# A change to a kernel

A Trainium2 kernel in raw Bass. Each change is traced through the code before it is run; then its result is given, and at the end why.

## The inputs

From the reference program:

~~~python
D_MODEL = 1024
BATCH = 1
SEQ = 256
DEPTH = 1
DEC_BATCH = 8
DEC_SEQ = 1
PAST_LEN = 2048
PAGE_SIZE = 128
N_META = 16
RET_HEADS = 4
RET_DK = 128
RET_DV = 256
RET_QK = RET_HEADS * RET_DK
RET_V = RET_HEADS * RET_DV
CHUNK = 128
LEAD_PAD = (-N_META) % CHUNK
ROPE_BASE = 10000.0
POOL_WINDOWS = (2, 4, 8, 16)
POOL_GROUPS = 4
POOL_GROUP_DIM = D_MODEL // 8
POOL_WIDTH = POOL_GROUPS * POOL_GROUP_DIM
POOL_BUF = max(POOL_WINDOWS) - 1
N_EXPERTS = 32
TOP_K = 4
D_FF = D_MODEL
SWIGLU_LIMIT = 7.0
SWIGLU_ALPHA = 1.702
MOE_BLOCK = 128
EPS = 1e-6
IN_WIDTHS = (RET_QK, RET_QK, RET_V, RET_V, POOL_WIDTH, D_MODEL, D_MODEL)
IN_TOTAL = sum(IN_WIDTHS)
IN_SPLITS = tuple(int(s) for s in np.cumsum(IN_WIDTHS)[:-1])
kernel_name = "gated_retention_pool_moe_step"
_drawn_inputs = setup_inputs
def setup_inputs(seed: int = 0) -> dict:
    key = jax.random.key(seed)
    ks = jax.random.split(key, 24)
    f32 = jnp.float32
    nrm = lambda k, shape, s: jax.random.normal(k, shape, f32) * s
    return {
        "x_prompt": nrm(ks[0], (BATCH, SEQ, D_MODEL), 1.0),
        "x_sample": nrm(ks[1], (DEC_BATCH, DEC_SEQ, D_MODEL), 1.0),
        "state_ret": nrm(ks[2], (DEPTH, DEC_BATCH, RET_HEADS, RET_DK, RET_DV), 0.5),
        "state_pool": nrm(ks[3], (DEPTH, DEC_BATCH, POOL_BUF, POOL_WIDTH), 1.0),
        "meta_tokens": nrm(ks[4], (N_META, D_MODEL), 1.0),
        "norm_mix": 1.0 + nrm(ks[5], (DEPTH, D_MODEL), 0.05),
        "w_in": nrm(ks[6], (DEPTH, D_MODEL, IN_TOTAL), D_MODEL ** -0.5),
        "ret_gn": 1.0 + nrm(ks[7], (DEPTH, RET_V), 0.05),
        "pool_w": nrm(ks[8], (DEPTH, POOL_GROUPS, POOL_GROUP_DIM, POOL_GROUP_DIM), POOL_GROUP_DIM ** -0.5),
        "pool_scale": 1.0 + nrm(ks[9], (DEPTH, POOL_WIDTH), 0.05),
        "w_ret_branch": nrm(ks[10], (DEPTH, RET_V, D_MODEL), RET_V ** -0.5),
        "w_pool_branch": nrm(ks[11], (DEPTH, POOL_WIDTH, D_MODEL), POOL_WIDTH ** -0.5),
        "w_out": nrm(ks[12], (DEPTH, D_MODEL, D_MODEL), D_MODEL ** -0.5),
        "norm_ffn": 1.0 + nrm(ks[13], (DEPTH, D_MODEL), 0.05),
        "w_router": nrm(ks[14], (DEPTH, D_MODEL, N_EXPERTS), D_MODEL ** -0.5),
        "b_router": nrm(ks[15], (DEPTH, N_EXPERTS), 0.01),
        "w_gate_up": nrm(ks[16], (DEPTH, N_EXPERTS, D_MODEL, 2 * D_FF), D_MODEL ** -0.5),
        "b_gate_up": nrm(ks[17], (DEPTH, N_EXPERTS, 2 * D_FF), 0.02),
        "w_down": nrm(ks[18], (DEPTH, N_EXPERTS, D_FF, D_MODEL), D_FF ** -0.5),
        "b_down": nrm(ks[19], (DEPTH, N_EXPERTS, D_MODEL), 0.02),
        "norm_final": 1.0 + nrm(ks[20], (D_MODEL,), 0.05),
    }
def setup_inputs(seed=0):
    import zlib
    import numpy as np
    out = dict(_drawn_inputs(seed))
    spreads = {}
    factors = {'b_gate_up': 5.648, 'b_down': 6.54}
    for name, (base, spread) in spreads.items():
        noise = np.random.default_rng([zlib.crc32(name.encode()), seed]).standard_normal(out[name].shape)
        drawn = base * np.exp(spread * noise) if base else spread * noise
        out[name] = __import__('jax').numpy.asarray(drawn.astype(out[name].dtype))
    for name, factor in factors.items():
        out[name] = (out[name] * factor).astype(out[name].dtype)
    return out
~~~

## The kernel

This version passes the check below. Parts that the changes do not touch are left out, as marked.

~~~python
from contextlib import ExitStack
import numpy as np
import concourse.bass as bass
from concourse import mybir
F32 = mybir.dt.float32
F32R = mybir.dt.float32r
I32 = mybir.dt.int32
U32 = mybir.dt.uint32
ALU = mybir.AluOpType
ACT = mybir.ActivationFunctionType
AX = mybir.AxisListType
P = 128
D = 1024
KD = D // P
NPR, NS, NM = 256, 8, 16
NT = NPR + NS
NA = NT + NM
H, DK, DV = 4, 128, 256
PG = 4
WINDOWS = (2, 4, 8, 16)
PBUF = 15
NE = 32
TOPK = 4
CAP = 64
NPASS = -(-NT // CAP)
NPAIR = NE // 2
# ... lines 27 to 33 left out
KC = KD // 2
# ... lines 35 to 41 left out
GATHERS = NPAIR + 1
# ... lines 43 to 45 left out
T_POOL, T_YB, T_YA, T_OUT, T_END = 44, 48, 56, 64, 72
AUX_BANKS = {}
# ... lines 48 to 73 left out
    last = 0
# ... lines 75 to 81 left out
C_PB = N_IN // 2
# ... lines 83 to 132 left out
def build(nc, ins, outs):
# ... lines 134 to 136 left out
    with ExitStack() as ctx:
        def sem(name):
            return ctx.enter_context(nc.semaphore(name))
        mixer_only = ExitStack()
        def sb(name, n, dt=F32, where=ctx):
            return where.enter_context(nc.sbuf_tensor(name, [P, n], dt))
# ... lines 143 to 165 left out
        consts = sb("consts", N_CONST)
        def const(name):
            o, w = CONST[name]
            return consts[:, o:o + w]
# ... lines 170 to 182 stand in the diff
        sumsq, rms, rstd = small[:, 40:44], small[:, 44:47], small[:, 48:51]
        top = small[:, 56:80].rearrange("p (t j) -> p t j", t=3)
        neg_top = small[:, 80:83]
        gate_sum, gate_rec = small[:, 84:87], small[:, 88:91]
        most = small[0:1, 92:93]
# ... lines 188 to 193 stand in the diff
        route = sb("route", 5 * 3 * NE).rearrange("p (a t e) -> p a t e", a=5, t=3)
        logits, expd, chosen, gates, gates_s = (route[:, a] for a in range(5))
# ... lines 196 to 202 stand in the diff
        gate_a = qk[:, 0:KD * NT].rearrange("p (k t) -> p k t", k=KD)
        vk = msb("vk", 2 * D + 2 * H * DK + DV + 2 * DK)
        tok = vk[:, 0:3 * D].rearrange("p (t d) -> p t d", t=3)
        v_tok = vk[:, 0:2 * D].rearrange("p (t v) -> p t v", t=2)
        k_tok = vk[:, 2 * D:2 * D + 2 * H * DK].rearrange("p (t d) -> p t d", t=2)
# ... lines 208 to 216 left out
        pooled = msb("pooled", PG * NT).rearrange("p (g t) -> p g t", g=PG)
        rs = msb("rs", 2 * H * DV)
        rows = rs[:, 0:D]
        ret_s = rs.rearrange("p (s h v) -> p s h v", s=2, h=H)
        sc = msb("sc", 2 * H * P)
# ... lines 222 to 243 stand in the diff
        g_b = sb("g_b", NT)
        hot_T = sb("hot_T", NT, F32R)
        slot_gate = sb("slot_gate", 4)[:, 0:1]
        out_sq = sb("out_sq", D)
        y_squares = (h_raw[:, 0], h_raw[:, 1], out_sq)
# ... lines 249 to 256 stand in the diff
        x_in = [sem(f"x_in{t}") for t in range(3)]
        ident_in, consts_in, rows_in, hist_in, misc_in, final_in = (
            sem(n) for n in ("ident_in", "consts_in", "rows_in", "hist_in", "misc_in", "final_in"))
        wmix_in = [sem(f"wmix_in{s}") for s in range(MIX_SLOTS)]
        state_in = [sem(f"state_in{s}") for s in range(4)]
        state_out = [sem(f"state_out{s}") for s in range(4)]
        expert_in = [sem(f"expert_in{s}") for s in range(RING)]
        stored, y_out = sem("stored"), sem("y_out")
        cleared, sq_done, rms_done, rstd_ready, rstd_turned, rstd_row_ready = (
            sem(n) for n in ("cleared", "sq_done", "rms_done", "rstd_ready", "rstd_turned", "rstd_row_ready"))
        params_turned, params_ready, x_turned, u_ready, kept = (
            sem(n) for n in ("params_turned", "params_ready", "x_turned", "u_ready", "kept"))
        tile_done, act_took, dve_took = sem("tile_done"), sem("act_took"), sem("dve_took")
        aux_done, aux_took, roped = sem("aux_done"), sem("aux_took"), sem("roped")
        pooled_ready, k_only_ready, k_meta_ready, few_cleared = (
            sem(n) for n in ("pooled_ready", "k_only_ready", "k_meta_ready", "few_cleared"))
# ... lines 273 to 279 stand in the diff
        dve_step, act_step, pool_step = sem("dve_step"), sem("act_step"), sem("pool_step")
        used, half_done = sem("used"), sem("half_done")
        one_hot_ready, pair_hot_ready, gated_ready, gathered, x_ready = (
            sem(n) for n in ("one_hot_ready", "pair_hot_ready", "gated_ready", "gathered", "x_ready"))
        raw_ready, hidden_turned, hidden_took, silu_ready, act_ready = (
# ... lines 285 to 291 stand in the diff
        bias_in = sem("bias_in")
        ffn_in, b_gu_in, gates_ready = (sem(n) for n in ("ffn_in", "b_gu_in", "gates_ready"))
        y_full, y_sq, y_summed, y_weighted, y_rms, y_rstd, y_ready, y_s_ready = (
            sem(n) for n in ("y_full", "y_sq", "y_summed", "y_weighted", "y_rms", "y_rstd", "y_ready", "y_s_ready"))
        class Steps:
# ... lines 297 to 302 left out
            def wait(self):
                self.eng.wait_ge(self.s, self.n + self.base)
        def wait_taken(eng, n):
            if n < T_YB:
                eng.wait_ge(act_took, n + 1)
            else:
                eng.wait_ge(dve_took, n - T_YB + 1)
        TILES = ((0, P), (P, P), (2 * P, NS))
# ... lines 311 to 340 left out
        def _(sp):
# ... lines 342 to 401 left out
            for t in range(2):
                sp.wait_ge(y_ready, t + 1)
                sp.dma_start(y_prompt[0, t * P:(t + 1) * P, :], normed[:, t, :]).then_inc(y_out, 16)
# ... lines 405 to 407 left out
            for s in range(4):
                sp.wait_ge(state_out[s], 32)
        @block.gpsimd
# ... lines 411 to 416 stand in the diff
            nc.gpsimd.memset(k_few[:, :], 0.0).then_inc(few_cleared, 1)
            nc.gpsimd.memset(q_only[:, :, :, :], 0.0).then_inc(few_cleared, 1)
            pool.wait_ge(wmix_in[0], 16)
# ... lines 420 to 425 left out
            pool.dma_start(pool_w, ins["pool_w"].rearrange("l g c e -> c (l g) e")).then_inc(misc_in, 16)
            pool.dma_start(w_router, ins["w_router"].rearrange("l (k p) e -> p (l k) e", p=P)).then_inc(misc_in, 16)
            pool.dma_start(b_router[:, :], ins["b_router"].broadcast_to([P, NE])).then_inc(misc_in, 16)
            pool.dma_start(pool_sample[0, :, 0:PBUF - 1, :], state_pool[0, :, 1:PBUF, :]).then_inc(stored, 16)
            def only_k(b):
                if b >= 2:
                    pool.wait_ge(aux_done, AUX_AT[("outer", b - 2)] + 1)
                nc.gpsimd.tensor_scalar(k_only[:, b % 2], k_few, const("of_row")[:, b:b + 1], None,
                                        ALU.mult).then_inc(k_only_ready, 1)
            pool.wait_ge(consts_in, 16)
            pool.wait_ge(aux_took, AUX_AT[("k", 3)] + 1)
            nc.gpsimd.tensor_scalar(k_meta, k_few, const("meta_dec"), None, ALU.mult).then_inc(k_meta_ready, 1)
# ... lines 438 to 440 left out
            for g, w in enumerate(WINDOWS):
                pool.wait_ge(act_took, P0 + g + 1)
                src, lag = p_ext[:, g], 1
                for i in range(g + 1):
# ... lines 445 to 447 left out
                    step.wait()
# ... lines 449 to 451 left out
                step(nc.gpsimd.tensor_tensor(hist_sum[:, g], hist_sum[:, g], p_s[:, g], ALU.add))
                step.wait()
                step(nc.gpsimd.tensor_scalar(hist_sum[:, g], hist_sum[:, g], 1.0 / w, None, ALU.mult))
                step(nc.gpsimd.tensor_tensor(pooled[:, g, 0:NPR], src[:, NM:n], p_ext[:, g, NM:n], ALU.subtract))
# ... lines 456 to 461 stand in the diff
                pool.wait_ge(aux_took, AUX_AT[("outer", b)] + 1)
                pool.dma_start(ret_sample[0, b].rearrange("h d v -> d h v"), state_s[:, b % 4]).then_inc(
                    state_out[b % 4], 16)
# ... lines 465 to 470 left out
                    pool.dma_start(state_s[:, s], state_ret[0, s + 4].rearrange("h d v -> d h v")).then_inc(
                        state_in[s], 16)
            pool.dma_start(ret_prompt[0, 0].rearrange("h d v -> d h v"), ret_s[:, 0]).then_inc(ret_out, 16)
# ... lines 474 to 484 stand in the diff
        @block.tensor
        def _(pe):
            mm = pe.matmul
            def aux(a):
# ... lines 489 to 491 left out
                kind, bank = a[0], AUX_BANKS[a][0]
                if kind == "v":
                    j = a[1]
                    pe.wait_ge(act_took, V0 + j + 1)
# ... lines 496 to 534 left out
                elif kind == "o":
                    c = a[1]
                    before = ("s_meta",) if c == 0 else ("s_next", 0)
# ... lines 538 to 558 left out
                elif kind == "z":
                    j = a[1]
                    for t in range(2):
                        last = pe.transpose(banks(bank)[:, t * P:(t + 1) * P], normed[:, t, j * P:(j + 1) * P], ident)
                last.then_inc(aux_done, 1)
            def read_state(b):
                pe.wait_ge(aux_took, AUX_AT[("outer", b)] + 1)
                for h in range(H):
# ... lines 567 to 572 stand in the diff
                for k in range(KD):
                    last = pe.transpose(psum[:, k, t * P:(t + 1) * P], tok[:, t, k * P:(k + 1) * P], ident)
                    if t == 2:
# ... lines 576 to 578 left out
            pe.transpose(psum[:, 1, 0:28], rows[0:28, 0:P], ident[0:28, 0:28]).then_inc(params_turned, 1)
            pe.wait_ge(rstd_ready, 1)
# ... lines 581 to 584 left out
            for n in range(T_END):
# ... lines 586 to 588 left out
                if n < N_IN:
# ... lines 590 to 592 left out
                    x, nk = u_T, KD
                elif n < T_YB:
                    width, nk = NT, 1
# ... lines 596 to 601 left out
                elif n < T_YA:
                    d = n - T_YB
                    i, cols, x, width, nk = C_PB + d // 4, (d % 4) * P, pooled, NT, PG
                    w = unit(8 + i % MIX_SLOTS).rearrange("p (k n) -> p k n", k=PG)
                    if d == 0:
                        pe.wait_ge(act_took, T_YB)
                else:
                    d = n - (T_YA if n < T_OUT else T_OUT)
                    i = (C_RET if n < T_OUT else C_OUT) + d // 2
                    cols, width, nk = (d % 2) * P, NT, KD
# ... lines 612 to 615 left out
                    if n == T_OUT:
                        pe.wait_ge(dve_took, T_OUT - T_YB)
# ... lines 618 to 620 left out
                if n == 1:
                    pe.wait_ge(params_ready, 1)
                    pe.wait_ge(kept, KD)
                for k in range(nk):
# ... lines 625 to 667 stand in the diff
                for i, n in order[2 * half:2 * half + 2]:
                    x = x_T[:, 2 * k + i, 1 - j]
                    gate, up = (slot(s)[:, i * UNIT + a + n * 512:i * UNIT + a + (n + 1) * 512] for a in (0, D))
                    first, final = k == 0 and i == 0, k == KC - 1 and i == 1
                    mm(psum[0:CAP, 2 * j + n], x, gate, start=first, stop=final)
# ... lines 673 to 691 left out
            def turn_hidden(r, p, j):
                for m in range(KD):
                    if m % 4 == 0:
                        pe.wait_ge(raw_ready, 2 * NE * r + 4 * p + 2 * j + 1 + m // 4)
                    f0 = m // 2 * 2 * P + m % 2
# ... lines 697 to 722 stand in the diff
                for t, (c0, n) in enumerate(TILES):
                    last = pe.transpose(psum[0:NE, 3, c0:c0 + n], gates[0:n, t], ident[0:n, 0:n])
                last.then_inc(gates_turned, 1)
            def turn_gated(r, p, bank):
# ... lines 727 to 730 left out
            def scatter(r, s, tiles, bias=False):
                for d in tiles:
                    if d >= 2:
                        pe.wait_ge(y_added, ADDS * r + KD * s + d)
                    o, c = psum[:, 6 + d % 2, 0:NT], slice(d * P, (d + 1) * P)
                    if bias:
                        mm(o, b_dn[0:NE, c], g_b[0:NE, :], start=True, stop=True).then_inc(scattered, 1)
                    else:
                        mm(o, out_hi[:, c], hot_T[:, :], start=True, stop=False)
                        mm(o, out_lo[:, c], hot_T[:, :], start=False, stop=True).then_inc(scattered, 1)
            def turn_y(t):
                c0, n = TILES[t]
                for d in range(KD):
                    mm(y_tok(t)[0:n, d * P:(d + 1) * P], y_T[:, d, c0:c0 + n], ident, start=d % 4 == 0, stop=False)
            def top_up(n, t):
                c0, rows_n = TILES[t]
                o, c = y_tok(t)[0:rows_n, n * 512:(n + 1) * 512], slice(n * 512, (n + 1) * 512)
                mm(o, hot_T[:, c0:c0 + rows_n], out_hi[:, c], start=False, stop=False)
                return mm(o, hot_T[:, c0:c0 + rows_n], out_lo[:, c], start=False, stop=True)
            def load_passes():
                pe.wait_ge(passes_ready, 1)
# ... lines 752 to 769 stand in the diff
                for c in range(KC, 2 * KC):
                    if c == KC + 1:
                        pe.wait_ge(bias_in, 16)
                        pe.wait_ge(hidden_took, NE * r + 1)
                    for half in range(2):
# ... lines 775 to 778 left out
                with pe.Fori(1, NPAIR) as p:
                    for c in range(KC):
# ... lines 781 to 784 left out
                        if c == 0:
                            pe.wait_ge(y_added, ADDS * r + KD * p + 1)
# ... lines 787 to 834 left out
        def _(act_e):
            step = Steps(act_e, act_step)
            A = nc.scalar.activation
# ... lines 838 to 851 left out
            for n in range(T_YB):
                act_e.wait_ge(tile_done, n + 1)
                ps = psum[:, n % 3]
# ... lines 855 to 880 left out
                else:
                    g = n - T_POOL
                    last = A(pooled[:, g], ps[:, 0:NT], ACT.Copy, scale=pool_scale[:, g:g + 1])
                last.then_inc(act_took, 1)
                if n in ROOT_AFTER:
                    i = ROOT_AFTER[n]
                    heads = 1 if i == 2 else H
# ... lines 888 to 923 stand in the diff
                act_e.wait_ge(used, last + 1)
                nc.scalar.copy(h_raw[:, j, 512:D], psum[:, 2 * j + 1]).then_inc(raw_ready, 1)
            def silu(r, p, j):
                act_e.wait_ge(gate_clipped, NE * r + 2 * p + j + 1)
                A(hs[:, :, :], hg[:, :, :], ACT.Silu, scale=ALPHA).then_inc(silu_ready, 1)
            def take_gates(r, p, bank):
                act_e.wait_ge(gated_turned, NPAIR * r + p + 1)
                A(g_T[:, :], psum[:, bank, 0:NT], ACT.Copy, accum_out=slot_gate).then_inc(g_T_ready, 1)
            def take_down(r, p, last):
                act_e.wait_ge(down_half, NPAIR * r + p + 1)
                act_e.wait_ge(g_T_ready, NPAIR * r + p + 1)
                A(out_hi[:, 0:512], psum[:, 4], ACT.Copy, scale=slot_gate).then_inc(out_ready, 1)
                act_e.wait_ge(used, last + 1)
                A(out_hi[:, 512:D], psum[:, 5], ACT.Copy, scale=slot_gate).then_inc(out_ready, 1)
            def load_passes():
# ... lines 939 to 951 stand in the diff
                take_hidden(r, 0, 1, chunk_number(r, None, 2 * KC - 1))
                silu(r, 0, 1)
# ... lines 954 to 971 left out
            for i, (n, t) in enumerate(Y_HALVES):
# ... lines 973 to 975 left out
                A(y_squares[t][0:rows_n, c], y_tok(t)[0:rows_n, c], ACT.Square,
                  accum_out=y_sums[0:rows_n, 3 * n + t:3 * n + t + 1]).then_inc(y_sq, 1)
# ... lines 978 to 984 left out
        def _(dve):
            V = nc.vector
            step = Steps(dve, dve_step)
            def aux(a):
                i = AUX_AT[a]
                dve.wait_ge(aux_done, i + 1)
                kind, bank = a[0], AUX_BANKS[a][0]
                ps = banks(bank)
# ... lines 993 to 1074 left out
            for n in range(T_OUT):
                if K0 <= n < P0:
# ... lines 1077 to 1087 left out
                    else:
# ... lines 1089 to 1093 left out
                        V.tensor_tensor(q_T[:, h], x[:, 0:NT], y[:, 0:NT], ALU.add).then_inc(roped, 1)
                        if h == H - 1:
                            dve.wait_ge(roped, 8)
                elif T_YB <= n < T_YA:
                    d = n - T_YB
                    dve.wait_ge(tile_done, n + 1)
                    dve.wait_ge(act_took, N_IN)
                    V.tensor_tensor(gate_b[:, d], psum[:, n % 3, 0:NT], gate_b[:, d], ALU.mult).then_inc(dve_took, 1)
                elif T_YA <= n:
                    d = n - T_YA
                    dve.wait_ge(tile_done, n + 1)
                    if d == 0:
                        dve.wait_ge(dve_took, T_YA - T_YB)
                    step(V.tensor_tensor(gate_a[:, d], psum[:, n % 3, 0:NT], gate_a[:, d], ALU.mult))
                    step.wait()
                    V.tensor_tensor(gate_a[:, d], gate_a[:, d], gate_b[:, d], ALU.add).then_inc(dve_took, 1)
                for a in AUX_AFTER[n]:
                    aux(a)
# ... lines 1112 to 1174 stand in the diff
            step.wait()
            step(V.tensor_reduce(gate_sum, gates[:, :, :], AX.X, ALU.add))
            step.wait()
            step(V.tensor_scalar(gate_sum, gate_sum, 1e-30, None, ALU.max))
            step.wait()
            step(V.reciprocal(gate_rec, gate_sum))
            step.wait()
            V.tensor_tensor(gates[:, :, :], gates[:, :, :],
                            gate_rec.rearrange("p (t a) -> p t a", a=1).broadcast_to([P, 3, NE]),
                            ALU.mult).then_inc(gates_ready, 1)
# ... lines 1185 to 1191 stand in the diff
            step(V.tensor_reduce(passes_f, beyond, AX.X, ALU.add))
            step.wait()
            V.tensor_copy(passes_i[0:1, 0:1], passes_f).then_inc(passes_ready, 1)
            def bias(e, m0):
                return b_gu[:, bass.ds(e, 1), m0:m0 + KD].rearrange("p a (m c) -> p (a m) c", c=1).broadcast_to(
                    [P, KD, CAP])
            def choose(r, g):
                dve.wait_ge(gathered, 2 * GATHERS * r + 2 * g)
                same_place(one_hot, 2 * g).then_inc(one_hot_ready, 1)
            def take_down(r, p):
                for n in range(2):
                    c = slice(n * 512, (n + 1) * 512)
                    dve.wait_ge(out_ready, 2 * NPAIR * r + 2 * p + 1 + n)
                    V.scalar_tensor_tensor(out_lo[:, c], psum[:, 4 + n], slot_gate, out_hi[:, c].bitcast(F32), ALU.mult,
                                           ALU.subtract).then_inc(out_split, 1)
# ... lines 1207 to 1214 left out
            def before_silu(r, p, j):
# ... lines 1216 to 1218 left out
                V.tensor_tensor(hg, turned[:, :, 0], bias(e, 0), ALU.add).then_inc(gate_biased, 1)
                V.tensor_tensor(hu, turned[:, :, 1], bias(e, KD), ALU.add).then_inc(hidden_took, 1)
# ... lines 1221 to 1224 left out
            def after_silu(r, p, j):
# ... lines 1226 to 1228 left out
                V.scalar_tensor_tensor(act_T[:, j], hu, 1.0, hs, ALU.add, ALU.mult).then_inc(act_ready, 1)
            def add_scattered(r, n):
                for d in range(KD):
                    dve.wait_ge(scattered, ADDS * r + KD * n + d + 1)
                    V.tensor_tensor(y_T[:, d], y_T[:, d], psum[:, 6 + d % 2, 0:NT], ALU.add).then_inc(y_added, 1)
            def load_passes():
                dve.wait_ge(passes_ready, 1)
# ... lines 1236 to 1246 stand in the diff
                dve.wait_ge(gates_turned, r + 1)
                V.memset(gates[:, :, :], 0.0).then_inc(gates_ready, 1)
                before_silu(r, 0, 1)
# ... lines 1250 to 1266 left out
            with dve.If(passes > 1):
                with dve.Fori(0, NPASS - 1) as past:
                    r = past + 1
                    with dve.If(passes > r):
# ... lines 1271 to 1277 stand in the diff
            for i, (n, t) in enumerate(Y_HALVES):
                rows_n = TILES[t][1]
                c = slice(n * 512, (n + 1) * 512)
                dve.wait_ge(y_sq, i + 1)
                if i == 5:
                    V.tensor_tensor(y_sum, y_sums[:, 0:3], y_sums[:, 3:6], ALU.add).then_inc(y_summed, 1)
                V.tensor_tensor(normed[0:rows_n, t, c], y_tok(t)[0:rows_n, c], w_final[0:rows_n, c], ALU.mult).then_inc(
                    y_weighted, 1)
            dve.wait_ge(y_rms, 1)
            V.reciprocal(rstd, rms).then_inc(y_rstd, 1)
            dve.wait_ge(y_weighted, 6)
            dve.wait_ge(y_rstd, 1)
            for t in range(2):
                V.tensor_scalar(normed[:, t], normed[:, t], rstd[:, t:t + 1], None, ALU.mult).then_inc(y_ready, 1)
# ... lines 1292 to 1307 left out
~~~

## The check

Each version is built for the chip and then run in the instruction-level simulator with its race detector on. The run must end, and the outputs must be finite and agree with the reference within bounds. A version can fail by a data race, a semaphore race, a deadlock, NaN or inf, wrong values, a read of memory that it has not written, or a refusal by the build. The simulator fills memory that was never written with NaN and refuses most reads of bytes that still belong to an earlier tile.

## Change 1, to the kernel above

~~~diff
--- before.py
+++ after.py
@@ -170,13 +170,11 @@
         ident, ones = const("ident"), const("ones")
         z_T = sb("z_T", KD * NT).rearrange("p (k t) -> p k t", k=KD)
         y_T = z_T
-        with ExitStack() as twice:
-            normed_lo = sb("normed_lo", 3 * D, F32R, twice).rearrange("p (t d) -> p t d", t=3)
         normed = sb("normed", 3 * D).rearrange("p (t d) -> p t d", t=3)
         params = sb("params", 28 + 16 * NE)
         norm_mix, gn_w, pool_scale, norm_ffn = (params[:, a:b] for a, b in ((0, 8), (8, 16), (16, 20), (20, 28)))
         b_gu = params[:, 28:28 + 16 * NE].rearrange("p (e m) -> p e m", e=NE)
-        small = sb("small", 128)
+        small = sb("small", 152)
         stats = small[:, 0:24].rearrange("p (h s) -> p h s", h=H)
         moments = small[:, 24:32].rearrange("p (h s) -> p h s", h=H)
         spread = small[:, 32:36]
@@ -188,6 +186,7 @@
         beyond = small[0:1, 96:104]
         passes_f = small[0:1, 104:105]
         y_sums, y_sum = small[:, 112:118], small[:, 118:121]
+        square_sums = small[:, 128:152].rearrange("p (t d) -> p t d", t=3)
         top_i = sb("top_i", 24, U32).rearrange("p (t j) -> p t j", t=3)
         top_f = sb("top_f", 24).rearrange("p (t j) -> p t j", t=3)
         passes_i = sb("passes_i", 4, I32)
@@ -196,7 +195,6 @@
         place = sb("place", 3 * (NE + 2)).rearrange("p (t e) -> p t e", t=3)
         x_kept = msb("x_kept", KD * NA).rearrange("p (k t) -> p k t", k=KD)
         u_T = msb("u_T", KD * NA).rearrange("p (k t) -> p k t", k=KD)
-        xn_T = u_T[:, :, 0:NT]
         qk = msb("qk", H * NT + H * NA)
         q_T = qk[:, 0:H * NT].rearrange("p (h t) -> p h t", h=H)
         k_T = qk[:, H * NT:].rearrange("p (h t) -> p h t", h=H)
@@ -222,22 +220,21 @@
         scores = sc.rearrange("p (c h i) -> p c h i", c=2, h=H)
         qd_all = msb("qd", 2 * H * P)
         qd = qd_all.rearrange("p (c h i) -> p c h i", c=2, h=H)
-        match = qd_all[:, 0:3 * TOPK * NE].rearrange("p (a e) -> p a e", e=NE)
+        match = qd_all[:, 0:3 * TOPK * NE].rearrange("p (t j e) -> p t j e", t=3, j=TOPK)
         pool_w = msb("pool_w", PG * P).rearrange("p (g e) -> p g e", g=PG)
         w_router = msb("w_router", KD * NE).rearrange("p (k e) -> p k e", k=KD)
         b_router = msb("b_router", NE)
         squares = qk[:, D:2 * D]
-        z_sq = rs[:, 0:D]
+        y_sq_out = rs[:, 0:D].rearrange("p (s c) -> p s c", c=P)
         w_ffn = rs[:, D:2 * D]
         mixer_only.close()
         x_T = sb("x_T", KD * P).rearrange("p (k j c) -> p k j c", k=KD, j=2)
         act_T = sb("act_T", 2 * KD * CAP).rearrange("p (j k c) -> p j k c", j=2, k=KD)
         h_raw = sb("h_raw", 2 * D).rearrange("p (j f) -> p j f", j=2)
         hg, hu, hs = (sb(n, KD * CAP).rearrange("p (m c) -> p m c", m=KD) for n in ("hg", "hu", "hs"))
-        normed_hi = sb("normed_hi", 3 * D, F32R).rearrange("p (t d) -> p t d", t=3)
         out_hi, out_lo = sb("out_hi", D, F32R), sb("out_lo", D, F32R)
-        one_hot = sb("one_hot", 3 * P, F32R).rearrange("p (t j c) -> p t j c", t=3, j=2)
-        pair_hot, gated = (sb(n, 3 * P).rearrange("p (t j c) -> p t j c", t=3, j=2) for n in ("pair_hot", "gated"))
+        one_hot, pair_hot, gated = (sb(n, 3 * P).rearrange("p (t j c) -> p t j c", t=3, j=2)
+                                    for n in ("one_hot", "pair_hot", "gated"))
         w_final = sb("w_final", D)
         b_dn = sb("b_dn", D)
         g_T = sb("g_T", NT)
@@ -249,8 +246,6 @@
         psum = ctx.enter_context(nc.psum_tensor("psum", [P, 8, 512], F32))
         def banks(a, n=1):
             return psum[:, a:a + n].rearrange("p b c -> p (b c)")
-        def h_tok(t):
-            return banks((4, 6)[t], 2)
         def y_tok(t):
             return banks((0, 2, 6)[t], 2)
         Y_HALVES = [(n, t) for n in range(2) for t in (2, 0, 1)]
@@ -273,7 +268,9 @@
         outer_read, o_s_ready, ret_out = sem("outer_read"), sem("o_s_ready"), sem("ret_out")
         spread_ready, spread_rooted = sem("spread_ready"), sem("spread_rooted")
         zeroed = sem("zeroed")
-        h_turned, xn_ready = sem("h_turned"), sem("xn_ready")
+        y_block_turned, y_squared, y_block_took, squares_summed, xn_ready, router_ready, totals_done = (
+            sem(n) for n in ("y_block_turned", "y_squared", "y_block_took", "squares_summed", "xn_ready", "router_ready",
+                             "totals_done"))
         logits_done, neg_ready, exp_ready, chosen_ready, placed, passes_ready, place_ready = (
             sem(n) for n in ("logits_done", "neg_ready", "exp_ready", "chosen_ready", "placed", "passes_ready",
                              "place_ready"))
@@ -285,7 +282,6 @@
             sem(n) for n in ("raw_ready", "hidden_turned", "hidden_took", "silu_ready", "act_ready"))
         gate_biased, gate_clipped, up_clipped = sem("gate_biased"), sem("gate_clipped"), sem("up_clipped")
         down_half, out_ready, out_split, hot_ready = (sem(n) for n in ("down_half", "out_ready", "out_split", "hot_ready"))
-        normed_split, normed_rest = sem("normed_split"), sem("normed_rest")
         gates_turned, g_T_ready, g_b_ready, scattered, y_added = (
             sem(n) for n in ("gates_turned", "g_T_ready", "g_b_ready", "scattered", "y_added"))
         gated_turned = sem("gated_turned")
@@ -411,6 +407,7 @@
         def _(pool):
             step = Steps(pool, pool_step)
             nc.gpsimd.memset(small[:, 0:4], 1.0).then_inc(cleared, 1)
+            nc.gpsimd.memset(square_sums[:, :, :], 0.0).then_inc(zeroed, 1)
             nc.gpsimd.memset(y_sums, 0.0).then_inc(zeroed, 1)
             nc.gpsimd.memset(tok[:, 2, :], 0.0).then_inc(cleared, 1)
             nc.gpsimd.memset(place[:, :, :], FAR).then_inc(zeroed, 1)
@@ -456,6 +453,10 @@
                 step.wait()
                 nc.gpsimd.tensor_tensor(pooled[:, g, NPR:NT], hist_sum[:, g], p_s[:, g],
                                         ALU.subtract).then_inc(pooled_ready, 1)
+            pool.wait_ge(params_ready, 1)
+            pool.wait_ge(misc_in, 3 * 16)
+            nc.gpsimd.tensor_tensor(w_router, w_router, norm_ffn.rearrange("p (k e) -> p k e", e=1).broadcast_to(
+                [P, KD, NE]), ALU.mult).then_inc(router_ready, 1)
             pool.wait_ge(aux_took, AUX_AT[("o", 1)] + 1)
             pool.dma_start(w_ffn, ins["norm_ffn"].broadcast_to([P, D])).then_inc(ffn_in, 16)
             for b in range(NS):
@@ -474,11 +475,11 @@
             pool.dma_start(pool_prompt[0, 0], p_rows[0:PBUF, :]).then_inc(stored, 16)
             pool.dma_start(pool_sample[0, :, PBUF - 1, :], p_rows[32:32 + NS, :]).then_inc(stored, 16)
             nc.gpsimd.memset(route[:, :, :, :], 0.0).then_inc(zeroed, 1)
-            nc.gpsimd.memset(top_f[:, :, :], float(NE)).then_inc(zeroed, 1)
+            nc.gpsimd.memset(top_i[:, :, :], NE).then_inc(zeroed, 1)
             pool.wait_ge(aux_done, AUX_AT[("z_s",)] + 1)
             nc.gpsimd.memset(normed[:, 2, :], 0.0).then_inc(zeroed, 1)
             pool.wait_ge(chosen_ready, 1)
-            pool.wait_ge(xn_ready, 4)
+            pool.wait_ge(xn_ready, 3)
             pool.dma_start(b_dn[0:NE, :], ins["b_down"].rearrange("l e d -> (l e) d")).then_inc(bias_in, 16)
             pool.dma_start(w_final[:, :], ins["norm_final"].rearrange("(a d) -> a d", a=1).broadcast_to([P, D])).then_inc(
                 final_in, 16)
@@ -567,6 +568,19 @@
                     last = mm(psum[32 * h:32 * h + 32, 3, 0:DV], q_only[:, h, b], state_s[:, b % 4, h], start=b == 0,
                               stop=b == NS - 1)
                 last.then_inc(outer_read, 1)
+            def turn_y_block(d):
+                pe.wait_ge(dve_took, T_OUT + d - T_YB + 1)
+                if d >= 2:
+                    pe.wait_ge(y_block_took, d - 1)
+                for t, (c0, n) in enumerate(TILES):
+                    last = pe.transpose(psum[0:n, 4 + d % 2, t * P:(t + 1) * P], y_T[:, d, c0:c0 + n], ident)
+                last.then_inc(y_block_turned, 1)
+                for t in (0, 2, 1):
+                    c0, n = TILES[t]
+                    last = mm(psum[0:n, 3, t * NE:(t + 1) * NE], y_T[:, d, c0:c0 + n], w_router[:, d],
+                              start=d == 0 and t == 0, stop=d == KD - 1 and t == 1)
+                if d == KD - 1:
+                    last.then_inc(logits_done, 1)
             pe.wait_ge(ident_in, 16)
             for t in range(3):
                 pe.wait_ge(x_in[t], 32 if t == 2 else 16)
@@ -625,43 +639,32 @@
                     if n == 0:
                         pe.wait_ge(u_ready, k + 1)
                     last = mm(o[:, 0:width], w[:, k, cols:cols + P], x[:, k, 0:width], start=k == 0, stop=k == nk - 1)
+                    if n > T_OUT and k == nk // 2 - 1:
+                        if n == T_OUT + 1:
+                            pe.wait_ge(router_ready, 1)
+                        turn_y_block(n - T_OUT - 1)
                 last.then_inc(tile_done, 1)
                 for a in AUX_AFTER[n]:
                     aux(a)
                 if 25 <= n < 25 + NS:
                     read_state(n - 25)
-            for t, (c0, n) in enumerate(TILES):
-                bank = (4, 6, 3)[t]
-                if t == 0:
-                    wait_taken(pe, T_END - 1)
-                    pe.wait_ge(consts_in, 16)
-                for d in range(KD):
-                    o = banks(bank, 2)[0:n, d * P:(d + 1) * P] if t < 2 else psum[0:n, 3 if d < 4 else 0,
-                                                                                 (d % 4) * P:(d % 4 + 1) * P]
-                    last = pe.transpose(o, y_T[:, d, c0:c0 + n], ident)
-                last.then_inc(h_turned, 1)
-            pe.wait_ge(act_took, T_YB + T_END - T_OUT)
-            for t, (c0, n) in enumerate(TILES):
-                for k in range(KD):
-                    last = mm(psum[0:n, 1, t * NE:(t + 1) * NE], xn_T[:, k, c0:c0 + n], w_router[:, k],
-                              start=k == 0, stop=k == KD - 1)
-            last.then_inc(logits_done, 1)
+            turn_y_block(KD - 1)
             pe.wait_ge(chosen_ready, 1)
             before = const("before")
-            for t, (_, n) in enumerate(TILES):
-                for s in range(t):
-                    mm(psum[0:n, 2, t * NE:(t + 1) * NE], ones[:, 0:n], chosen[:, s], start=s == 0, stop=False)
-                mm(psum[0:n, 2, t * NE:(t + 1) * NE], before[0:n, 0:n], chosen[0:n, t], start=t == 0, stop=True)
-            for t, (_, n) in enumerate(TILES):
-                last = mm(psum[:, 2, 3 * NE:4 * NE], ones[0:n, :], chosen[0:n, t], start=t == 0, stop=t == 2)
-            last.then_inc(placed, 1)
+            mm(psum[:, 6, 0:3 * NE], before, chosen.rearrange("p t e -> p (t e)"), start=True, stop=False)
+            mm(psum[:, 6, NE:3 * NE].rearrange("p (t e) -> p t e", t=2), ones, chosen[:, 0:1].broadcast_to([P, 2, NE]),
+               start=False, stop=False)
+            mm(psum[:, 6, 2 * NE:3 * NE], ones, chosen[:, 1], start=False, stop=True).then_inc(placed, 1)
+            for t in range(3):
+                last = mm(psum[:, 2, 0:NE], ones, chosen[:, t], start=t == 0, stop=t == 2)
+            last.then_inc(totals_done, 1)
             def use_gate_up(r, p, c, j, half):
                 k = BODY[c][2] if p is not None else HEAD[c][2]
                 e = 2 * (0 if p is None else p) + j
                 s = chunk_slot(p, c)
                 if half == 0:
-                    if k == 0:
-                        pe.wait_ge(x_ready, 2 * GATHERS * r + e + 2 + j)
+                    if k % 2 == 0:
+                        pe.wait_ge(x_ready, 2 * GATHERS * r + e + 1 + j + k // 2)
                     pe.wait_ge(expert_in[s], chunk_there(r, p, c))
                 order = [(i, n) for n in range(2) for i in range(2)] if k == KC - 1 else [(i, n) for i in range(2)
                                                                                           for n in range(2)]
@@ -697,26 +700,16 @@
                     last = pe.transpose(psum[:, 6 + m // 4, (m % 4) * P:(m % 4 + 1) * P],
                                         h_raw[:, j, f0:f0 - m % 2 + 2 * P:2], ident)
                 last.then_inc(hidden_turned, 1)
-            def gather_first():
-                pe.wait_ge(one_hot_ready, 1)
-                for half in range(2):
-                    for k in range(4 * half, 4 * half + 4):
-                        d0 = k // 2 * 2 * P + k % 2
-                        for t in range(3):
-                            last = mm(psum[:, half, (k % 4) * P:(k % 4 + 1) * P],
-                                      normed[:, t, d0:d0 - k % 2 + 2 * P:2],
-                                      one_hot[:, t].rearrange("p j c -> p (j c)").bitcast(F32), start=t == 0, stop=t == 2)
-                    last.then_inc(gathered, 1)
             def gather(r, g, half, bank):
+                first = CAP if isinstance(g, int) and g == 0 else 0
                 if half == 0:
                     pe.wait_ge(one_hot_ready, GATHERS * r + g + 1)
                 for k in range(4 * half, 4 * half + 4):
                     d0 = k // 2 * 2 * P + k % 2
                     for t in range(3):
-                        hot = one_hot[:, t].rearrange("p j c -> p (j c)")
-                        o = psum[:, bank + half, (k % 4) * P:(k % 4 + 1) * P]
-                        mm(o, normed_hi[:, t, d0:d0 - k % 2 + 2 * P:2], hot, start=t == 0, stop=False)
-                        last = mm(o, normed_lo[:, t, d0:d0 - k % 2 + 2 * P:2], hot, start=False, stop=t == 2)
+                        last = mm(psum[:, bank + half, (k % 4) * P + first:(k % 4 + 1) * P],
+                                  normed[:, t, d0:d0 - k % 2 + 2 * P:2],
+                                  one_hot[:, t].rearrange("p j c -> p (j c)")[:, first:], start=t == 0, stop=t == 2)
                 last.then_inc(gathered, 1)
             def turn_gates(r):
                 pe.wait_ge(gates_ready, r + 1)
@@ -752,18 +745,16 @@
                 return pe.value_load(passes_i[0:1, 0:1], min_val=1, max_val=NPASS)
             def one_pass(r, known=None):
                 if known is None:
-                    gather_first()
-                else:
-                    gather(r, 0, 0, 0)
-                    gather(r, 0, 1, 0)
+                    pe.wait_ge(xn_ready, 3)
+                gather(r, 0, 0, 0)
+                gather(r, 0, 1, 0)
                 for c in range(KC):
                     for half in range(2):
                         use_gate_up(r, None, c, 0, half)
-                    if c == 0:
+                    if c == 2:
                         turn_gates(r)
                 pe.wait_ge(y_added, ADDS * r + 1)
                 turn_hidden(r, 0, 0)
-                pe.wait_ge(normed_rest, 3)
                 gather(r, 1, 0, 0)
                 gather(r, 1, 1, 0)
                 pe.wait_ge(g_b_ready, r + 1)
@@ -888,36 +879,37 @@
                     act_e.wait_ge(spread_ready, i + 1)
                     A(spread[:, 0:heads], moments[:, 0:heads, 1], ACT.Sqrt, bias=const("eps")[:, 0:1]).then_inc(
                         spread_rooted, 1)
-            for n in range(T_OUT, T_END):
-                act_e.wait_ge(dve_took, n - T_YB + 1)
-                A(xn_T[:, n - T_OUT], y_T[:, n - T_OUT], ACT.Copy, scale=norm_ffn[:, n - T_OUT:n - T_OUT + 1]).then_inc(
-                    act_took, 1)
+            A(small[:, 1:2], small[:, 0:1], ACT.Sqrt)
             act_e.wait_ge(ret_out, 16)
-            for t, (_, n) in enumerate(TILES):
-                act_e.wait_ge(h_turned, t + 1)
-                if t:
-                    act_e.wait_ge(sq_done, 3 + t)
-                if t < 2:
-                    A(z_sq[0:n], h_tok(t), ACT.Square, accum_out=sumsq[0:n, t:t + 1]).then_inc(sq_done, 1)
-                else:
-                    A(z_sq[0:n, 0:512], psum[0:n, 3], ACT.Square, accum_out=sumsq[0:n, 2:3]).then_inc(sq_done, 1)
-                    A(z_sq[0:n, 512:], psum[0:n, 0], ACT.Square, accum_out=sumsq[0:n, 3:4]).then_inc(sq_done, 1)
-            act_e.wait_ge(sq_done, 7)
-            A(sumsq[0:NS, 2:3], sumsq[0:NS, 2:3], ACT.Identity, bias=sumsq[0:NS, 3:4]).then_inc(sq_done, 1)
-            act_e.wait_ge(sq_done, 8)
-            for t, (_, n) in enumerate(TILES):
-                A(rms[0:n, t:t + 1], sumsq[0:n, t:t + 1], ACT.Sqrt, bias=const("eps")[0:n, 0:1], scale=1.0 / D).then_inc(
-                    rms_done, 1)
-            act_e.wait_ge(neg_ready, 1)
-            act_e.wait_ge(zeroed, 5)
-            for t, (_, n) in enumerate(TILES):
-                A(expd[0:n, t], logits[0:n, t], ACT.Exp, bias=neg_top[0:n, t:t + 1]).then_inc(exp_ready, 1)
-            A(sumsq[0:1, 0:1], sumsq[0:1, 0:1], ACT.Silu).then_inc(out_split, 1)
+            for d in range(KD):
+                act_e.wait_ge(y_block_turned, d + 1)
+                for t, (_, n) in enumerate(TILES):
+                    if 3 * d + t >= 8:
+                        act_e.wait_ge(y_squared, 3 * d + t - 7)
+                    A(y_sq_out[0:n, (3 * d + t) % 8], psum[0:n, 4 + d % 2, t * P:(t + 1) * P], ACT.Square,
+                      accum_out=square_sums[0:n, t, d:d + 1]).then_inc(y_squared, 1)
+            act_e.wait_ge(squares_summed, 1)
+            A(rms, sumsq[:, 0:3], ACT.Sqrt, bias=const("eps")[:, 0:1], scale=1.0 / D).then_inc(rms_done, 1)
+            act_e.wait_ge(y_block_took, KD)
+            act_e.wait_ge(rstd_ready, 2)
+            for t in range(3):
+                A(normed[:, t], normed[:, t], ACT.Copy, scale=rstd[:, t:t + 1]).then_inc(xn_ready, 1)
             def take_x(r, g, bank):
                 for half in range(2):
                     act_e.wait_ge(gathered, 2 * GATHERS * r + 2 * g + 1 + half)
                     nc.scalar.copy(x_T[:, 4 * half:4 * half + 4].rearrange("p k j c -> p (k j c)"),
                                    psum[:, bank + half]).then_inc(x_ready, 1)
+            def take_first_x(r):
+                for half in range(2):
+                    act_e.wait_ge(gathered, 2 * GATHERS * r + 1 + half)
+                    nc.scalar.copy(x_T[:, 4 * half:4 * half + 4, 1], psum[:, half].rearrange(
+                        "p (k j c) -> p k j c", k=4, j=2)[:, :, 1]).then_inc(x_ready, 1)
+            def exponents():
+                act_e.wait_ge(neg_ready, 1)
+                act_e.wait_ge(zeroed, 6)
+                for t, (_, n) in enumerate(TILES):
+                    A(expd[0:n, t], logits[0:n, t], ACT.Exp, bias=neg_top[0:n, t:t + 1]).then_inc(exp_ready, 1)
+                A(sumsq[0:1, 0:1], sumsq[0:1, 0:1], ACT.Silu).then_inc(out_split, 1)
             def take_hidden(r, p, j, last):
                 act_e.wait_ge(half_done, NE * r + 2 * p + j + 1)
                 nc.scalar.copy(h_raw[:, j, 0:512], psum[:, 2 * j]).then_inc(raw_ready, 1)
@@ -939,13 +931,11 @@
                 act_e.wait_ge(passes_ready, 1)
                 return act_e.value_load(passes_i[0:1, 0:1], min_val=1, max_val=NPASS)
             def one_pass(r, known=None):
-                take_x(r, 0, 0)
+                take_first_x(r)
+                if known is None:
+                    exponents()
                 act_e.wait_ge(gates_turned, r + 1)
                 nc.scalar.copy(g_b[0:NE, :], psum[0:NE, 3, 0:NT]).then_inc(g_b_ready, 1)
-                if known is None:
-                    act_e.wait_ge(xn_ready, 4)
-                    for t in range(3):
-                        nc.scalar.copy(normed_hi[:, t], normed[:, t]).then_inc(normed_split, 1)
                 take_hidden(r, 0, 0, chunk_number(r, None, KC - 1))
                 silu(r, 0, 0)
                 take_x(r, 1, 0)
@@ -1112,63 +1102,67 @@
                 if n == 33:
                     dve.wait_ge(outer_read, NS)
                     group_norm(2, psum[:, 3, 0:DV], 1).then_inc(o_s_ready, 1)
+            def take_y_block(d):
+                dve.wait_ge(y_squared, 3 * d + 3)
+                ps, c = psum[:, 4 + d % 2], slice(d * P, (d + 1) * P)
+                V.tensor_tensor(normed[:, 0:2, c], ps[:, 0:2 * P].rearrange("p (t c) -> p t c", t=2),
+                                w_ffn[:, c].rearrange("p (t c) -> p t c", t=1).broadcast_to([P, 2, P]), ALU.mult)
+                V.tensor_tensor(normed[0:NS, 2, c], ps[0:NS, 2 * P:3 * P], w_ffn[0:NS, c], ALU.mult).then_inc(
+                    y_block_took, 1)
             for n in range(T_OUT, T_END):
+                d = n - T_OUT
                 dve.wait_ge(tile_done, n + 1)
-                V.tensor_tensor(y_T[:, n - T_OUT], psum[:, n % 3, 0:NT], x_kept[:, n - T_OUT, 0:NT], ALU.add).then_inc(
-                    dve_took, 1)
-            dve.wait_ge(rms_done, 4)
+                V.tensor_tensor(y_T[:, d], psum[:, n % 3, 0:NT], x_kept[:, d, 0:NT], ALU.add).then_inc(dve_took, 1)
+                if d == 1:
+                    dve.wait_ge(ffn_in, 16)
+                    dve.wait_ge(zeroed, 6)
+                if d >= 1:
+                    take_y_block(d - 1)
+            dve.wait_ge(y_squared, 3 * KD)
+            V.tensor_reduce(sumsq[:, 0:3], square_sums[:, :, :], AX.X, ALU.add).then_inc(squares_summed, 1)
+            take_y_block(KD - 1)
+            dve.wait_ge(rms_done, 2)
+            V.reciprocal(rstd, rms).then_inc(rstd_ready, 1)
+            dve.wait_ge(rstd_ready, 2)
+            dve.wait_ge(logits_done, 1)
             for t, (_, n) in enumerate(TILES):
-                step(V.reciprocal(rstd[0:n, t:t + 1], rms[0:n, t:t + 1]))
-            step.wait()
-            dve.wait_ge(logits_done, 1)
-            dve.wait_ge(zeroed, 5)
-            for t, (_, n) in enumerate(TILES):
-                step(V.scalar_tensor_tensor(logits[0:n, t], psum[0:n, 1, t * NE:(t + 1) * NE], rstd[0:n, t:t + 1],
+                step(V.scalar_tensor_tensor(logits[0:n, t], psum[0:n, 3, t * NE:(t + 1) * NE], rstd[0:n, t:t + 1],
                                             b_router[0:n, :], ALU.mult, ALU.add))
             step.wait()
             for t, (_, n) in enumerate(TILES):
                 step(V.max(top[0:n, t], logits[0:n, t]))
             step.wait()
             for t, (_, n) in enumerate(TILES):
-                last = V.tensor_scalar(neg_top[0:n, t:t + 1], top[0:n, t, 0:1], -1.0, None, ALU.mult)
-            last.then_inc(neg_ready, 1)
-            for t, (_, n) in enumerate(TILES):
                 step(V.max_index(top_i[0:n, t], top[0:n, t], logits[0:n, t]))
             step.wait()
-            for t, (_, n) in enumerate(TILES):
-                step(V.tensor_copy(top_f[0:n, t], top_i[0:n, t]))
-            step.wait()
-            for t in range(3):
-                step(V.tensor_tensor(match[:, 4 * t:4 * t + 4],
-                                     const("experts").rearrange("p (a e) -> p a e", a=1).broadcast_to([P, TOPK, NE]),
-                                     top_f[:, t, 0:TOPK].rearrange("p (j a) -> p j a", a=1).broadcast_to(
-                                         [P, TOPK, NE]), ALU.is_equal))
-            step.wait()
-            for t in range(3):
-                last = V.tensor_reduce(chosen[:, t], match[:, 4 * t:4 * t + 4].rearrange("p j e -> p e j"), AX.X,
-                                       ALU.add)
-                if t == 2:
-                    last.then_inc(chosen_ready, 1)
+            step(V.tensor_copy(top_f[:, :, :], top_i[:, :, :]))
+            step.wait()
+            step(V.tensor_tensor(match,
+                                 const("experts").rearrange("p (t j e) -> p t j e", t=1, j=1).broadcast_to(
+                                     [P, 3, TOPK, NE]),
+                                 top_f[:, :, 0:TOPK].rearrange("p t (j e) -> p t j e", e=1).broadcast_to(
+                                     [P, 3, TOPK, NE]), ALU.is_equal))
+            step.wait()
+            V.tensor_reduce(chosen[:, :, :], match.rearrange("p t j e -> p t e j"), AX.X, ALU.add).then_inc(
+                chosen_ready, 1)
             dve.wait_ge(chosen_ready, 1)
             step(V.tensor_scalar(place[:, :, 1:NE + 1], chosen[:, :, :], -FAR, FAR, ALU.mult, ALU.add))
-            dve.wait_ge(ffn_in, 16)
-            for t, (_, n) in enumerate(TILES):
-                parts = [(h_tok(t), slice(0, D))] if t < 2 else [(psum[:, 3], slice(0, 512)), (psum[:, 0], slice(512, D))]
-                for h, c in parts:
-                    V.scalar_tensor_tensor(normed[0:n, t, c], h[0:n], rstd[0:n, t:t + 1], w_ffn[0:n, c], ALU.mult,
-                                           ALU.mult).then_inc(xn_ready, 1)
             step.wait()
             dve.wait_ge(placed, 1)
-            step(V.tensor_tensor(place[:, 0:2, 1:NE + 1], place[:, 0:2, 1:NE + 1],
-                                 psum[:, 2, 0:2 * NE].rearrange("p (t e) -> p t e", t=2), ALU.add))
-            step(V.tensor_tensor(place[0:NS, 2, 1:NE + 1], place[0:NS, 2, 1:NE + 1], psum[0:NS, 2, 2 * NE:3 * NE],
-                                 ALU.add))
+            step(V.tensor_tensor(place[:, :, 1:NE + 1], place[:, :, 1:NE + 1],
+                                 psum[:, 6, 0:3 * NE].rearrange("p (t e) -> p t e", t=3), ALU.add))
             step.wait()
             iota = const("iota").rearrange("p (t j c) -> p t j c", t=1, j=1).broadcast_to([P, 3, 2, CAP])
             def same_place(out, c0):
                 return V.tensor_tensor(out, iota, place[:, :, bass.ds(c0, 2)].rearrange(
                     "p t (j c) -> p t j c", c=1).broadcast_to([P, 3, 2, CAP]), ALU.is_equal)
-            same_place(one_hot, 0).then_inc(one_hot_ready, 1)
+            def choose_first():
+                V.tensor_tensor(one_hot[:, :, 1], iota[:, :, 0], place[:, :, 1:2].broadcast_to([P, 3, CAP]),
+                                ALU.is_equal).then_inc(one_hot_ready, 1)
+            choose_first()
+            for t, (_, n) in enumerate(TILES):
+                last = V.tensor_scalar(neg_top[0:n, t:t + 1], top[0:n, t, 0:1], -1.0, None, ALU.mult)
+            last.then_inc(neg_ready, 1)
             dve.wait_ge(exp_ready, 3)
             dve.wait_ge(chosen_ready, 1)
             step(V.tensor_tensor(gates[:, :, :], expd[:, :, :], chosen[:, :, :], ALU.mult))
@@ -1185,7 +1179,8 @@
             dve.wait_ge(gates_ready, 1)
             V.tensor_scalar(gates_s[:, :, :], gates[:, :, :], 1.0 / ALPHA, None, ALU.mult).then_inc(y_added, 1)
             dve.wait_ge(y_added, 1)
-            step(V.tensor_reduce(most, psum[0:1, 2, 3 * NE:4 * NE], AX.X, ALU.max))
+            dve.wait_ge(totals_done, 1)
+            step(V.tensor_reduce(most, psum[0:1, 2, 0:NE], AX.X, ALU.max))
             step.wait()
             step(V.tensor_scalar(beyond, const("passes")[0:1], most, None, ALU.is_lt))
             step.wait()
@@ -1236,11 +1231,6 @@
                 return dve.value_load(passes_i[0:1, 0:1], min_val=1, max_val=NPASS)
             def one_pass(r, known=None):
                 choose(r, 1)
-                if known is None:
-                    for t in range(3):
-                        dve.wait_ge(normed_split, t + 1)
-                        V.tensor_tensor(normed_lo[:, t], normed[:, t], normed_hi[:, t].bitcast(F32), ALU.subtract).then_inc(
-                            normed_rest, 1)
                 before_silu(r, 0, 0)
                 after_silu(r, 0, 0)
                 add_scattered(r, 0)
@@ -1271,7 +1261,8 @@
                         V.tensor_scalar(place[:, :, :], place[:, :, :], float(CAP), None, ALU.subtract).then_inc(
                             place_ready, 1)
                         dve.wait_ge(place_ready, r)
-                        choose(r, 0)
+                        dve.wait_ge(gathered, 2 * GATHERS * r)
+                        choose_first()
                         add_scattered(past, NPAIR)
                         one_pass(r, passes)
             dve.wait_ge(final_in, 16)
~~~

### Trace

1. Hunks in order.
 - `normed_lo` goes, `small` grows from 128 to 152 columns, and `square_sums` is `small[:, 128:152]`.
 - `xn_T` and `normed_hi` go. `match` becomes 4-D, `z_sq` becomes `y_sq_out` (8 slots of 128 in `rs[:, 0:D]`), and `one_hot` becomes F32.
 - Semaphores: `h_turned`, `normed_split` and `normed_rest` go; `y_block_turned`, `y_squared`, `y_block_took`, `squares_summed`, `router_ready` and `totals_done` come.
 - Pool: a memset of `square_sums`, a scaling of `w_router` by `norm_ffn`, a memset of `top_i` to NE, and a wait on `xn_ready` 3.
 - PE: `turn_y_block` (banks 4, 5 and 3), placement in bank 6, totals in bank 2, a finer `x_ready` wait in `use_gate_up`, a half-width first gather in banks 0 and 1, and `turn_gates` at c == 2.
 - ACT: squares per block, the scaling of `normed`, `take_first_x`, `exponents`.
 - DVE: `take_y_block`, whole-tile routing operations, `choose_first`.

2. Pool. `zeroed` now counts `square_sums`, `y_sums`, `place`, `route`, `top_i` and `normed[:, 2]`, which is six, and the printed waits ask for 6. `w_router` is scaled after `params_ready` 1 and `misc_in` 48; three `misc_in` DMAs are printed, and lines 420 to 425 are left out. PE waits `router_ready` 1 at n = 65, ahead of the first read of `w_router`. In the Pool hunks nothing printed fails.

3. Can `turn_y_block` deadlock? At n = 65 PE runs d = 0 and waits `dve_took` >= 64+0-48+1 = 17, which DVE gives after tile 64; that tile's `tile_done` is already issued. At n = 68, d = 3: it waits `dve_took` 20 and `y_block_took` 2. DVE takes block 1 in its iteration d = 2, which needs `y_squared` 6. ACT gives that from `y_block_turned` 2, set by PE at n = 66. The last, d = 7, runs after the loop and waits `dve_took` 24 and `y_block_took` 6; DVE takes block 5 in iteration 6. No cycle.

4. Are banks 4 and 5 ordered? ACT reads bank 4 + d%2 after `y_block_turned` d+1. DVE reads it after all three squares, `y_squared` 3d+3. PE rewrites it for d+2 after `y_block_took` d+1, so each bank passes from PE to ACT to DVE to PE. `y_sq_out` slot (3d+t)%8 is rewritten only after `y_squared` >= 3d+t-7, meaning that its former writer is complete. Instruction 8 waits for 1, and instruction 23 for 16. That ordering holds.

5. Does the interleaved logits group lose sums in bank 3? `start` is set only for d = 0, t = 0, whose output spans 128 partitions. The Trainium skill (PSUM page) says that this clears the bits of the whole bank in the quadrants written, and that a matmul without the flag overwrites where the bit is clear. At d = 0, t = 2 (columns 64:96, 8 partitions) and t = 1 (columns 32:64) therefore overwrite; from d = 1 all three add. The columns are disjoint. The transposes between them go to banks 4 and 5. The sums survive.

6. Normalisation. `square_sums` is zero outside the written rows, so the whole-tile reduce is finite, and Sqrt with eps gives a finite `rms`. The new `rms_done` 2 and `rstd_ready` 2 each follow an earlier count of 1. ACT scales `normed` after `y_block_took` 8 and `rstd_ready` 2. Rows 8 and up of `normed[:, 2]` are zeroed by Pool, and DVE waits `zeroed` 6 before it writes there. `w_ffn` is covered by `ffn_in` 16.

7. Routing and placement. `top_i` rows beyond 8 in t = 2 hold 32, which matches no expert, so `chosen` is zero there and full-width operations read written bytes. Bank 6: the first matmul starts columns 0:96, the second adds tile 0's totals to t = 1 and 2, and the third adds tile 1's to t = 2. That equals the old prefix counts. The totals in bank 2 have `totals_done`, and DVE waits for it before `most`. The values agree.

8. The first gather. `first` = 64 restricts the output to columns 64:128 of each 128 and the operand to `one_hot` j = 1, exactly what `choose_first` writes from `place[:, :, 1:2]` (expert 0). ACT's `take_first_x` copies only j = 1, and head j = 0 multiplies by `x_T[:, 2 * k + i, 1 - j]`, index 1. No unwritten half is read.

9. The finer wait: `if k % 2 == 0: pe.wait_ge(x_ready, 2 * GATHERS * r + e + 1 + j + k // 2)`. With r = 0, p = None, j = 0: e = 0, so k = 0 waits for 1 and k = 2 for 2; the old wait at k = 0 asked for 2. As reads of `x_T` this is enough: k = 0 and 1 read blocks 0 to 3, copied by half 0, and k = 2 and 3 read blocks 4 to 7, copied by half 1. For j = 1 the counts are 3 and 4, also right for reads.

10. The old wait also released the gather banks. Who still reads banks 0 and 1 when k = 0 starts? `gather(r, 0, 0, 0)` and `gather(r, 0, 1, 0)` fill `psum[:, bank + half]`, so half 0 is bank 0 and half 1 is bank 1. ACT reads `psum[:, half]` in two copies, each incrementing `x_ready` once. PE then issues `mm(psum[0:CAP, 2 * j + n], x, gate, start=first, ...)`. With j = 0, n = 0 goes to bank 0 and n = 1 to bank 1. For k = 0 the order is (0,0), (0,1), (1,0), (1,1), so the second gate matmul already writes bank 1, partitions 0:64, all 512 columns.

11. Does anything order that write after ACT's second copy? PE has seen only `x_ready` >= 1, the copy of bank 0. Its other wait there, `expert_in[s]`, concerns weights. `gathered` 2 orders PE's gather before ACT's read, the other direction. The next wait that covers the copy is `x_ready` 2 at k = 2, after eight gate matmuls and their up counterparts. The (0,1) write is therefore unordered against ACT's read of the same bytes at partitions 0:64, columns 64:128 of each block. The PSUM page states that a TensorE write with a ScalarE read in one bank and quadrant must be guarded by a semaphore; the hardware does not arbitrate. HEAD's table is left out, but `first = k == 0 and i == 0` needs k = 0 first for the sum to be right.

12. Remaining places. Head j = 1 writes banks 2 and 3 while gather 1 uses banks 0 and 1, so the finer wait does no harm there. Body banks are in lines left out. In later passes `choose_first` follows `gathered` 2 * GATHERS * r, so `one_hot` is safe, but each pass repeats step 11's pattern. ACT runs `take_first_x` before `exponents`, and DVE writes `one_hot` before waiting `exp_ready`, so no cycle arises there.

13. One fault is found: the first expert's gate matmul into bank 1 is released by the copy of bank 0 alone. It lies on the path of every run, with no ordering edge, whatever the timing. The values would often be right if the copy happens to finish during the first matmul, but the accesses remain unordered and the race detector should report them. Forecast: a data race in PSUM bank 1.

Verdict before the run: it fails with a data race (chance of passing: 8 in 100).

### Result

The version failed with a data race.

~~~text
PsumBankConflict: PSUM bank conflict (core 0): Activation READ(psum) and the earlier PE WRITE(psum) both use PSUM bank 1, partitions 0-31, and nothing orders them: the earlier instruction is PE instruction #799 and engine Activation is only synchronized with PE instructions through #792.
Prior Instruction I-1700 :  PE Matmult out=[dt.float32@psum_set+512:[[4096, 64], [1, 512]]] in=[dt.float32@ring_set+2560:[[24576, 128], [1, 512]], dt.float32@x_T_set+192:[[1024, 128], [1, 64]]] start_tensor_calc=False stop_tensor_calc=False tile_size=(128, 64) tile_position=(0, 0) 
Current Instruction I-3081 : ACT TensorCopy wait:S[gathered]>=2 out=[dt.float32@x_T_set+576:[[1024, 128], [128, 4], [1, 64]]] in=[dt.float32@psum_set+576:[[4096, 128], [128, 4], [1, 64]]]  update:S[x_ready]++1
~~~

## Trying a fix

Steps 10 and 11 found it. I-3081 reads `psum_set+576`, bank 1, on `gathered` 2; I-1700 (`x_T_set+192`) is the (1,1) gate matmul at k = 0, also bank 1. Bank 1 needs `x_ready` one higher; n-major order supplies it while bank 0 keeps the early start.

~~~diff
--- before.py
+++ after.py
@@ -663,9 +663,9 @@
                 e = 2 * (0 if p is None else p) + j
                 s = chunk_slot(p, c)
+                if k == 0:
+                    pe.wait_ge(x_ready, 2 * GATHERS * r + e + 1 + j + half)
                 if half == 0:
-                    if k % 2 == 0:
-                        pe.wait_ge(x_ready, 2 * GATHERS * r + e + 1 + j + k // 2)
                     pe.wait_ge(expert_in[s], chunk_there(r, p, c))
-                order = [(i, n) for n in range(2) for i in range(2)] if k == KC - 1 else [(i, n) for i in range(2)
+                order = [(i, n) for n in range(2) for i in range(2)] if k in (0, KC - 1) else [(i, n) for i in range(2)
                                                                                           for n in range(2)]
                 for i, n in order[2 * half:2 * half + 2]:
~~~

At k = 0, half 0 now writes only bank 2 * j after the first copy, and half 1 writes bank 2 * j + 1 after the second. Every later k follows both copies, so the reads of `x_T` stay covered, and each n still starts at i = 0. No count or space total changes. The left-out tail of `use_gate_up` likely tolerates this order, since the last chunk already uses it. The main risk is a second fault behind the first. Chance of passing: 77 in 100.

The patched version passed the check.

The run confirms that the bank-1 writes at k = 0 needed the second copy; the patched version was not run on a chip. It cures the fault. Given up is part of the early start: the two n = 1 gate matmuls of k = 0 and all of k = 1 now follow the second copy. "Every later k follows both copies" rests on the left-out HEAD and BODY running k = 0 first. The body was not tested alone.

## Why change 1 failed

The PSUM page of the Trainium skill gives the rule: a TensorE write and a ScalarE read of one bank and quadrant need a semaphore between them. Before the change, the full `x_ready` count at k = 0 supplied it for both banks. `gathered` orders ACT behind the gather, not behind a later matmul. Overlapping on a chip, the pair raises `PSUM_COLLISION` and the read may return wrong data; how often they would overlap was not measured. Even without an overlap in time, a matmul that writes bank 1 before the copy replaces gathered values that the copy has still to read.

The trace in hindsight. Steps 10 and 11 decided it. The matmul that the result names is (1, 1), a later write to bank 1 than the (0, 1) of step 11, and unordered in the same way.

Step 11's "after eight gate matmuls and their up counterparts" holds if HEAD runs k in order: `use_gate_up` then issues four gate matmuls each for k = 0 and k = 1 before the k = 2 wait. That table and the up matmuls are left out.

Step 12's "each pass repeats step 11's pattern" follows from the r term, but no run showed it. The patched version changes the wait and the order in `use_gate_up`, which the later passes share. Step 2's `misc_in` count and step 12's body banks rested on left-out lines.

To carry over. When a wait for several copies is split so that a consumer starts after the first, check which PSUM banks that consumer writes as well as what it reads: the old wait may also have kept it off a bank that a later copy still reads.
